# A change to a kernel

A Trainium2 kernel in raw Bass. Each change is traced through the code before it is run; then its result is given, and at the end why.

## The inputs

From the reference program:

~~~python
D_MODEL = 1024
BATCH = 1
SEQ = 1024
DEPTH = 2
DEC_BATCH = 1
DEC_SEQ = 64
PAST_LEN = 1024
CHUNK = 64
Q_BLOCK = 128
FOX_HEADS = 8
FOX_HD = 64
FOX_W = FOX_HEADS * FOX_HD
FOX_SCALE = FOX_HD ** -0.5
SWA_HEADS = 8
SWA_KV_HEADS = 2
SWA_GROUP = SWA_HEADS // SWA_KV_HEADS
SWA_HD = 64
SWA_W = SWA_HEADS * SWA_HD
SWA_KV_W = SWA_KV_HEADS * SWA_HD
SWA_SCALE = SWA_HD ** -0.5
SWA_WINDOW = 128
SWA_BACK_CHUNKS = SWA_WINDOW // CHUNK
SWA_KEEP = SWA_WINDOW
MIX_W = FOX_W + SWA_W
IN_SPLITS = (FOX_W, 2 * FOX_W, 3 * FOX_W, 3 * FOX_W + FOX_HEADS, 3 * FOX_W + FOX_HEADS + SWA_W, 3 * FOX_W + FOX_HEADS + SWA_W + SWA_KV_W)
IN_COLS = 3 * FOX_W + FOX_HEADS + SWA_W + 2 * SWA_KV_W
N_MEM = 256
MEM_HEADS = 4
MEM_HD = 128
MEM_W = MEM_HEADS * MEM_HD
MEM_SCALE = MEM_HD ** -0.5
D_FF = 2816
CONV_W = 3
ROPE_THETA = 10000.0
EPS = 1e-6
NEG = -1e30
kernel_name = 'hymba_fox_swa_sink_convglu_stream_step'
~~~

The reference program's inputs, by name, type and shape:

~~~text
x_prompt: float32 [1, 1024, 1024]
x_sample: float32 [1, 64, 1024]
mem_prompt: float32 [1, 256, 1024]
cache_fox_k: float32 [2, 1, 1024, 8, 64]
cache_fox_v: float32 [2, 1, 1024, 8, 64]
cache_fox_logf: float32 [2, 1, 1024, 8]
cache_swa_k: float32 [2, 1, 128, 2, 64]
cache_swa_v: float32 [2, 1, 128, 2, 64]
cache_mem_k: float32 [2, 1, 256, 4, 128]
cache_mem_v: float32 [2, 1, 256, 4, 128]
state_conv: float32 [2, 1, 2, 2816]
ln_mix: float32 [2, 1024]
w_in: float32 [2, 1024, 2312]
b_f: float32 [2, 8]
swa_sinks: float32 [2, 8]
w_out: float32 [2, 1024, 1024]
ln_mem: float32 [2, 1024]
ln_memtok: float32 [2, 1024]
w_mq: float32 [2, 1024, 512]
w_mk: float32 [2, 1024, 512]
w_mv: float32 [2, 1024, 512]
w_mo: float32 [2, 512, 1024]
ln_ffn: float32 [2, 1024]
w_up: float32 [2, 1024, 5632]
w_conv: float32 [2, 3, 2816]
b_conv: float32 [2, 2816]
w_down: float32 [2, 2816, 1024]
ln_final: float32 [1024]
~~~

## The kernel

This version passes the check below. Parts that the changes do not touch are left out, as marked.

~~~python
from contextlib import ExitStack, contextmanager
import numpy as np
import concourse.bass as bass
from concourse import mybir
F32 = mybir.dt.float32
F32R = mybir.dt.float32r
ACT = mybir.ActivationFunctionType
ALU = mybir.AluOpType
ds = bass.ds
DEPTH, D, SEQ, DEC, PAST = 2, 1024, 1024, 64, 1024
T = SEQ + DEC
KT = D // 128
FOX_H, HD = 8, 64
SWA_H, SWA_KV = 8, 2
PAIRS = FOX_H // 2
# ... lines 16 to 18 left out
NB = SEQ // 128
KEEP = 128
EPS = 1e-6
NEG = -1e30
CH = [(0, 384), (384, 768), (768, T)]
# ... lines 24 to 45 left out
    def at(self, kind, more=0, scale=1):
        value = self.n[kind] * scale + more
        for turn, per in self.loops:
            if per[kind]:
                value = turn * (per[kind] * scale) + value
        return value
# ... lines 52 to 65 left out
    def add(self, kind, k=1):
        self.n[kind] += k
# ... lines 68 to 74 left out
    before = dict(place.n)
# ... lines 76 to 78 left out
    place.n = dict(before)
# ... lines 80 to 83 left out
    place.n = {k: before[k] + turns * per[k] for k in before}
# ... lines 85 to 92 left out
def encoder_step(nc, xT, memT, slabs, layer_c, final_c, clogf, swa_tail_k, swa_tail_v,
                 o_y, o_fk, o_fv, o_lf, o_sk, o_sv, o_mk, o_mv, o_cv, o_tk, o_tv):
    ctx = ExitStack()
    with ctx:
        def sem(name):
            return ctx.enter_context(nc.semaphore(name))
        at = [(nc.sbuf_base + 31) // 32 * 32]
# ... lines 100 to 108 left out
        HH, HL = (sb(n, [128, KT, T], F32R) for n in ("HH", "HL"))
# ... lines 110 to 123 left out
        one = sb("one", [128, 1])
# ... lines 125 to 140 left out
        T32 = sb("T32", [128, T])
# ... lines 142 to 162 left out
        RX = here("RX", [128, T], F32, PR0 + 4 * 1536)
        MT = here("MT", [128, 2, MEM], F32, PR0 + 4 * 1536)
        QX = here("QX", [128, T], F32, U0 + 4 * T)
# ... lines 166 to 190 left out
        full = [sem("full0"), sem("full1")]
        free = [sem("free0"), sem("free1")]
        third_free = sem("third_free")
# ... lines 194 to 201 left out
        t32_out = sem("t32_out")
# ... lines 203 to 206 left out
        bias_in, trig_in, swap_in, roped = sem("bias_in"), sem("trig_in"), sem("swap_in"), sem("roped")
# ... lines 208 to 218 left out
        def over_tile(place, op, last_reader=False):
# ... lines 220 to 231 left out
        def fox_steps():
            steps = []
            order = []
            for h in (1, 0):
                for i in range(NB // 2):
                    order += [(h, NB - 1 - i), (1 - h, i)]
            for h, i in order:
                n = (i + 1) * 128
                tiles = [(j * 128, 128) for j in range(i + 1)]
                steps.append(dict(kind="fox", h=h, i=i, width=n, heads=1,
                                  pieces=[("set", 0, 0, n, XR[:, h, 0:n], big, None)],
                                  groups=[tiles[a:a + 4] for a in range(0, i + 1, 4)],
                                  outs=[(64 * h, 64, 0, 64 * h, i * 128, 128)], scale=FOX_SCALE))
            tiles = [(j * 128, 128) for j in range(PAST // 128)]
            steps.insert(0, dict(kind="fox_s", width=PAST + DEC, heads=1,
                              pieces=[("set", 0, 0, PAST, XR[:, 2, 0:PAST], big, None),
                                      ("group", 0, PAST, DEC, XR[:, 2, PAST:T], NM1, None)],
                              groups=[tiles[0:4], tiles[4:8], [(PAST, DEC)]],
                              outs=[(64 * h, 64, 64 * h, 64 * h, SEQ, DEC) for h in range(2)], scale=FOX_SCALE))
            return steps
        def swa_steps(pair):
            steps = []
            kv = 64 * (pair // 2)
            for i in range(NB):
                n = 128 if i == 0 else 256
                steps.append(dict(kind="swa", i=i, pair=pair, width=512, heads=2,
                                  pieces=[("set", 512 * h, 256 * h, n, band[:, 256 - n:256],
                                           NSK[:, 2 * pair + h:2 * pair + h + 1], 2 * pair + h) for h in range(2)],
                                  groups=[[(256 * h + 128 * j, 128) for h in range(2) for j in range(n // 128)]],
                                  outs=[(kv, 64, 128 * h, 64 * h, i * 128, 128) for h in range(2)], scale=FOX_SCALE))
            steps.insert(0, dict(kind="swa_s", pair=pair, width=KEEP + DEC, heads=1,
                              pieces=[("set", 0, 0, KEEP + DEC, zero[:, 0:KEEP + DEC],
                                       NSK[:, SWA_H + pair:SWA_H + pair + 1], SWA_H + pair)],
                              groups=[[(0, 128), (128, DEC)]],
                              outs=[(kv, 64, 64 * h, 64 * h, SEQ, DEC) for h in range(2)], scale=FOX_SCALE))
            return steps
        def mem_steps(head):
            steps = [dict(kind="mem", i=i, head=head, width=MEM, heads=1,
                          pieces=[("set", 0, 0, MEM, zero[:, 0:MEM], big, None)],
                          groups=[[(0, 128), (128, 128)]],
                          outs=[(0, 128, 0, 0, i * 128, 128)], scale=MEM_SCALE) for i in range(NB)]
            steps.insert(0, dict(kind="mem_s", head=head, width=MEM, heads=1,
                              pieces=[("set", 0, 0, MEM, zero[:, 0:MEM], big, None)],
                              groups=[[(0, 128), (128, 128)]],
                              outs=[(0, 128, 0, 0, SEQ, DEC)], scale=MEM_SCALE))
            return steps
        V_GROUPS = [[0, 1, 2], [3, 4], [5, 6], [7, 8]]
# ... lines 279 to 283 left out
        def _(sp):
# ... lines 285 to 291 left out
            with sp.Fori(1, DEPTH * N_SLABS // 4) as turn:
                for s in range(4):
                    sp.wait_ge(w_ready, turn * 4 + (s - 3))
                    sp.dma_start(RAW[:, s, :], slabs[ds(turn * 4 + s, 1)].rearrange("o p n -> p (o n)")).then_inc(raw_in[s], 16)
# ... lines 296 to 301 left out
            sp.wait_ge(t32_out, 16 + 16 * DEPTH * (2 * PAIRS + 1 + 2 * MEM_H))
            sp.wait_ge(co_out, 16 + 16 * DEPTH)
        @block.gpsimd
        def _(pool):
# ... lines 306 to 308 left out
            pool.memset(one[:], 1.0).then_inc(memset_ok, 1)
# ... lines 310 to 323 left out
        def _(pe0):
# ... lines 325 to 329 left out
            held_groups = []
            owed = []
            state = {"last": None, "bare": False}
            def mm(pe, *a, **k):
                ins = pe.matmul(*a, **k)
                state["last"], state["bare"] = ins, not owed
                if owed:
                    ins.then_inc(owed.pop(0), 1)
            def signal(s, now=False):
                if state["bare"]:
                    state["last"].then_inc(s, 1)
                    state["bare"] = False
                else:
                    assert not now
                    owed.append(s)
# ... lines 345 to 348 left out
            def at(s, c):
                return THIRD if c == 2 else s * 1024 + c * 512
            def products(pe, s, steps, chunks, first, last):
                for cs in ([c for c in (range(2), range(2, 3)) if c[0] < len(chunks)] if first else [range(3)]):
# ... lines 353 to 355 left out
                    for i, terms in enumerate(steps):
                        for k, (w, x) in enumerate(terms):
                            for c in cs:
                                if c < len(chunks):
                                    a, b = chunks[c]
                                    o = at(s, c)
                                    mm(pe, PS[:, o:o + b - a], w, x[:, a:b], start=(first and i == 0 and k == 0),
                                       stop=(last and i == len(steps) - 1 and k == len(terms) - 1))
            def done(s):
                signal(full[s], now=True)
                place.add("use")
# ... lines 367 to 371 left out
            def project(pe, xh, xl, chunks, fresh=None):
                s = claim(pe)
                for half in range(2):
                    slot = slab(pe)
                    for ks in ((0, 1), (2,), (3,)):
                        steps = []
                        for k in ks:
                            kt = half * 4 + k
                            if fresh is not None and k == ks[-1]:
                                pe.wait_ge(h_ready, place.at("ntile", fresh + kt + 1))
                            steps.append([(w[:, slot, k * 128:(k + 1) * 128], x[:, kt, :])
                                          for w, x in ((WH, xh), (WH, xl), (WL, xh))])
                        products(pe, s, steps, chunks, kt == 1, kt == KT - 1)
                    if half == 0:
                        signal(w_used, now=True)
                done(s)
                signal(w_used)
            def down(pe, b):
                slots = None
                for m in range(KT):
# ... lines 392 to 396 left out
                    if m % 4 < 3:
                        products(pe, s, steps, CH, True, True)
                    else:
                        products(pe, s, steps[:1], CH, True, False)
                        signal(w_used, now=True)
                        products(pe, s, steps[1:], CH, False, True)
# ... lines 403 to 405 left out
            def stat(pe, width):
                s = claim(pe)
                pe.wait_ge(stat_ready, place.at("norm", 1))
                products(pe, s, [[(mean_r[:], SH[:]), (mean_r[:], SL[:])]], CH if width == T else [(0, width)], True, True)
                done(s)
                place.add("norm")
            def value_tiles(pe, tiles_of, rows_of, back):
                place.add("use", -back)
                pe.wait_ge(free[place.bank_set()], place.set_count(2))
                place.add("use", back)
                for tiles in tiles_of:
                    wait_apart(pe, const_in, 80, [(g_free, place.at("group", 1))])
                    b = 6 + place.n["group"] % 2
                    for j, tile in enumerate(tiles):
                        rows = rows_of(tile)
                        mm(pe, PS[0:rows, b * 512 + j * 128:b * 512 + (j + 1) * 128],
# ... lines 422 to 427 stand in the diff
                def product(out, width, lh, ll, rh, rl, mask=None):
                    for a, b, last in ((lh, rh, False), (lh, rl, False), (ll, rh, True)):
                        for c in range(0, width, 512):
                            e = min(width, c + 512)
                            mm(pe, PS[:, out + c:out + e], a, b[:, c:e], start=(a is lh and b is rh),
                               stop=last and not (mask is not None and e == width))
                    if mask is not None:
                        n = mask.shape[1]
                        mm(pe, PS[:, out + width - n:out + width], ident_r[:], mask[:], start=False, stop=True)
                if st["kind"] == "fox":
# ... lines 438 to 450 left out
                elif st["kind"] == "swa_s":
                    slot = slab(pe)
                    held["v"] = slot
                    product(o, KEEP, QSH[:], QSL[:], WH[:, slot, 0:KEEP], WL[:, slot, 0:KEEP])
                    product(o + KEEP, DEC, QSH[:], QSL[:], KH[:, SEQ:T], KL[:, SEQ:T])
# ... lines 456 to 466 left out
                if st["kind"] == "fox_s":
                    signal(w_used)
                    signal(w_used)
                    pe.wait_ge(g_free, place.at("group", 1))
                    b = (6 + place.n["group"] % 2) * 512
                    product(b, DEC, QSH[:], QSL[:], KH[:, SEQ:T], KL[:, SEQ:T], tail_mask_r)
                    signal(g_full, now=True)
                    place.add("group")
            def transposes(pe, st, s):
                pe.wait_ge(p_ready, place.at("step", s + 1))
                for tiles in st["groups"]:
                    wait_apart(pe, const_in, 80, [(g_free, place.at("group", 1))])
                    b = 6 + place.n["group"] % 2
# ... lines 480 to 483 left out
                    held_groups.append(place.at("group", 3))
                    place.add("group")
                signal(p_used)
            def values(pe, st, s, ring, held):
# ... lines 488 to 491 left out
                for gi, tiles in enumerate(st["groups"]):
                    pe.wait_ge(g_free, held_groups[ring + gi])
# ... lines 494 to 497 left out
                    for j, (col, rows) in enumerate(tiles):
                        out, n, q0, first, last = o, 128, 0, tile == 0, tile == n_tiles - 1
# ... lines 500 to 503 left out
                        elif st["kind"] == "swa":
# ... lines 505 to 507 left out
                            out, first, last = o + 128 * h, tile % per == 0, tile % per == per - 1
                        elif st["kind"] == "swa_s":
                            if tile == 0:
                                v = [x[:, held["v"], KEEP:2 * KEEP] for x in (WH, WL)]
# ... lines 512 to 516 left out
                        else:
                            c = MEM + tile * 128
                            v = [x[:, held["v"], c:c + 128] for x in (WH, WL)]
                            n, q0 = DEC, 64
                        p = [x[0:rows, slot, j * 128 + q0:j * 128 + q0 + n] for x in (PTH, PTL)]
                        for a, b, k in ((0, 0, 0), (0, 1, 1), (1, 0, 2)):
                            mm(pe, PS[:, out:out + n], v[a], p[b], start=(first and k == 0), stop=(last and k == 2))
# ... lines 524 to 527 left out
                    if held_slot is not None:
# ... lines 529 to 531 left out
            def attention(pe, steps, hooks, ready=None):
                if ready:
                    pe.wait_ge(*ready)
                elif steps[0]["kind"] != "mem_s":
                    pe.wait_ge(attn_ready, place.at("attn", 1))
                    place.add("attn")
                held_groups.clear()
                rings = [0]
                for st in steps:
                    rings.append(rings[-1] + len(st["groups"]))
                held = {}
                for s in range(-1, len(steps) + 3):
                    if 2 <= s < len(steps) + 2:
                        transposes(pe, steps[s - 2], s - 2)
                    if s >= 3:
                        values(pe, steps[s - 3], s - 3, rings[s - 3], held)
                    if s in hooks:
                        hooks[s]()
                    if s + 1 < len(steps):
                        scores(pe, steps[s + 1], held)
                place.add("step", len(steps))
                place.add("ring", rings[-1])
            def own_values(tile):
                return 128 if tile < NB else DEC
            pe0.wait_ge(memset_ok, 4)
            stat(pe0, MEM)
            def layer(pe, l):
                stat(pe, T)
                project(pe, HH, HL, CH, fresh=0)
                place.add("ntile", KT)
# ... lines 562 to 583 stand in the diff
                for m in range(2 * MEM_H):
                    project(pe, MH, ML, [(0, MEM)], fresh=0)
                    if m == STAT_AT - 1:
                        stat(pe, T)
                    if m > MEM_H:
                        value_tiles(pe, [[0, 1]], lambda tile: 128, 2)
                value_tiles(pe, [[0, 1]], lambda tile: 128, 1)
                place.add("ntile", KT)
                ready = (free[place.bank_set()], place.set_count(2))
                project(pe, HH, HL, CH, fresh=0)
                for head in range(MEM_H):
                    attention(pe, mem_steps(head), {3: lambda: project(pe, HH, HL, CH)} if head < MEM_H - 1 else {},
# ... lines 596 to 601 left out
                def up(pe):
                    for _ in range(4):
                        project(pe, HH, HL, CH, fresh=0)
# ... lines 605 to 626 left out
        def wait_read(eng, place):
            eng.wait_ge(free[place.bank_set()], place.set_count(2))
        def wait_full(eng, place):
            eng.wait_ge(full[place.bank_set()], place.set_count(1))
# ... lines 631 to 635 left out
        def _(act0):
            place = Place()
            act0.sem_inc(t32_out, 16)
# ... lines 639 to 651 left out
            def fill_t32(act, width=T, last_reader=False):
                act.wait_ge(t32_out, place.at("store", 16, 16))
                if width == T:
                    ins = over_tile(place, lambda src, a, b: copy(act, like(T32, a, b), src), last_reader)
                else:
                    o = place.bank_set() * 1024
                    ins = copy(act, T32[:, 0:width], PS[:, o:o + width])
                return ins
            def store_t32(act, out, a, b):
                act.dma_start(out, T32[:, a:b]).then_inc(t32_out, 16)
                place.add("store")
            def group_hi(act, tiles_areas, out):
                act.wait_ge(g_full, place.at("group", 1))
                b = (6 + place.n["group"] % 2) * 512
                hi(act, [(out[0:rows, c:c + n], PS[0:rows, b + c:b + c + n]) for rows, c, n in tiles_areas])
                place.add("group")
            def value_groups(act, groups, rows_of, first=0):
                for tiles in groups:
                    areas = group_areas([(0, rows_of(t)) for t in tiles])
                    group_hi(act, areas, VH[:, (first + tiles[0]) * 128:])
# ... lines 672 to 679 left out
            def inverse_rms(act, out, width):
                wait_full(act, place)
                if width == T:
                    over_tile(place, lambda src, a, b: act.activation(like(out, a, b), src, ACT.Ln, bias=eps[:]),
                              last_reader=True)
# ... lines 685 to 690 left out
                place.add("use")
# ... lines 692 to 699 left out
            def attention(act, steps, r, hooks, each=None):
                n = len(steps)
                for s in range(n + 3):
                    if 2 <= s < n + 2:
                        for tiles in steps[s - 2]["groups"]:
                            act.wait_ge(pt_used, place.at("ring", 1))
                            slot = ring[0] % 3
                            group_hi(act, group_areas(tiles), PTH[:, slot, :])
                            ring[0] += 1
                            place.add("ring")
                    if s < n:
                        st = steps[s]
                        wait_read(act, place)
                        place.add("use")
                        if st["kind"] == "fox_s":
                            act.wait_ge(g_free, place.at("group", 3))
                            place.add("group")
                        for h, (a, b) in enumerate(step_areas(st)):
                            sink = st["pieces"][h][6]
                            if sink is not None:
                                act.activation(ES[:, s % 3, h:h + 1], NSK[:, sink:sink + 1], ACT.Exp,
                                               bias=NM[:, s % 3, h:h + 1], scale=-1.0)
                            p = probs(st, s % 3, a, b)
                            ins = act.activation(p, p, ACT.Exp,
                                                 bias=NM[:, s % 3, h:h + 1], scale=-1.0, accum_out=SM[:, s % 3, h:h + 1])
                        ins.then_inc(e_ready, 1)
                    if s >= 3:
                        act.wait_ge(o_full, place.at("step", s - 2))
                        hi(act, [(G0H[g:g + rows, r, t:t + m], PS[p:p + rows, OUTS + c:OUTS + c + m])
                                 for p, rows, c, g, t, m in steps[s - 3]["outs"]])
                    if each and 2 <= s < 2 + KT:
                        each(s - 2)
                    if s in hooks:
                        hooks[s]()
                place.add("step", n)
                ring[0] = 0
            ring = [0]
            def down(act, with_squares):
                for m in range(KT):
                    if with_squares:
                        dst = squares(act, m, lambda: wait_read(act, place))
                        act.activation(dst[:], XT[:, m, :], ACT.Square).then_inc(sq_ready, 1)
# ... lines 742 to 756 stand in the diff
                dst = squares(act0, m, lambda: None)
                act0.activation(dst[:, 0:MEM], MR[:, m, :], ACT.Square).then_inc(sq_ready, 1)
            split_sums(act0, MEM)
            inverse_rms(act0, RM, MEM)
            for m in range(KT):
                dst = squares(act0, m, lambda: act0.wait_ge(x_in[m], 16))
                act0.activation(dst[:], XT[:, m, :], ACT.Square).then_inc(sq_ready, 1)
            split_sums(act0, T)
            def layer(act, l):
                wait_all_read(act, place)
                act.dma_start(LC[:], layer_c[ds(l, 1)].rearrange("o p n -> p (o n)")).then_inc(lc_in, 16)
                act.dma_start(CLF[:], clogf[ds(l, 1)].rearrange("o p n -> p (o n)")).then_inc(lc_in, 16)
                inverse_rms(act, PR[:, 0, :], T)
                normalised_hi(act, HH, lambda kt: PR[:, 1 + kt % 2, :])
                act.wait_ge(lc_in, place.at("layer", 32, 32))
                wait_full(act, place)
                over_tile(place, lambda src, a, b: act.activation(like(FZ, a, b), src[0:8], ACT.Identity,
                                                                  bias=LC[0:8, C_BF:C_BF + 1]), last_reader=True)
                wait_read(act, place)
                place.add("use")
                wait_own(act, act.activation(FA[:], FZ[:], ACT.Abs))
                wait_own(act, act.activation(FA[:], FA[:], ACT.Exp, scale=-1.0))
                act.activation(FA[:], FA[:], ACT.Ln, bias=one[0:8, :]).then_inc(ln_done, 1)
                act.wait_ge(lf_ready, place.at("layer", 1))
                act.dma_start(o_lf[ds(l, 1)].rearrange("o p n -> p (o n)"), FL[:]).then_inc(lf_out, 16)
                act.wait_ge(c_ready, place.at("layer", 1))
                act.dma_start(decays, C8[:]).then_inc(c_stored, 16)
                def fox(act, turn):
                    def biases(pair):
# ... lines 786 to 788 left out
                        for h in range(2):
                            row = decays[ds(pair * 2 + h, 1), :]
                            act.dma_start(XR[:, h, 0:SEQ], row[:, 0:SEQ].to_broadcast([128, SEQ])).then_inc(bias_in, 16)
                            act.dma_start(XR[64 * h:64 * h + 64, 2, :], row[:, SEQ:N_C8].to_broadcast([64, T])).then_inc(bias_in, 16)
                    def keys(pair):
                        wait_full(act, place)
                        fill_t32(act).then_inc(act_self, 1)
# ... lines 796 to 798 left out
                        store_t32(act, o_fk[ds(l * PAIRS + pair, 1)].rearrange("o p n -> p (o n)"), 0, T)
                        place.add("use")
                    def queries():
                        wait_full(act, place)
                        hi_tile(act, QH)
                        place.add("use")
                    def value_tile(pair):
                        wait_full(act, place)
                        fill_t32(act, last_reader=True)
                        wait_read(act, place)
                        place.add("use")
                        store_t32(act, o_fv[ds(l * PAIRS + pair, 1)].rearrange("o p n -> p (o n)"), 0, T)
                    def value_hook():
                        value_groups(act, V_GROUPS, lambda t: 128 if t < NB else DEC)
                    def next_keys():
                        biases(turn * 2 + 1)
                        keys(turn * 2 + 1)
                    keys(turn * 2)
                    queries()
                    biases(turn * 2)
                    n = len(fox_steps())
                    attention(act, fox_steps(), 0, {1: lambda: value_tile(turn * 2), 2: value_hook,
                                                    n - 1: next_keys, n: queries})
                    attention(act, fox_steps(), 1, {1: lambda: value_tile(turn * 2 + 1), 2: value_hook})
                    down(act, False)
                repeat(act, place, 2, fox)
# ... lines 825 to 860 stand in the diff
                    if pair % 2:
                        down(act, last)
                def norm_tile(kt):
                    tile_hi(act, HH, lambda kt: PR[:, 1 + kt % 2, :], kt)
                for m in range(2 * MEM_H):
                    wait_full(act, place)
                    ins = fill_t32(act, MEM)
                    o = place.bank_set() * 1024
                    h = m % MEM_H
                    out = (o_mk if m < MEM_H else o_mv)[ds(l * MEM_H + h, 1)].rearrange("o p n -> p (o n)")
# ... lines 871 to 878 left out
                    place.add("use")
                    store_t32(act, out, 0, MEM)
                    if m >= MEM_H:
                        value_groups(act, [[0, 1]], lambda t: 128, first=2 * h)
# ... lines 883 to 889 left out
                def memory_queries(head):
                    wait_full(act, place)
                    hi_tile(act, QUERIES[head % 2][0])
                    place.add("use")
                memory_queries(0)
                for head in range(MEM_H):
                    attention(act, mem_steps(head), head % 2,
# ... lines 897 to 900 left out
                normalised_hi(act, HH, lambda kt: PR[:, 1 + kt % 2, :])
                act.wait_ge(co_out, place.at("layer", 16, 16))
                act.wait_ge(t32_out, place.at("store", 16, 16))
                def gates(act, f, g):
                    for r in range(2):
# ... lines 906 to 908 left out
                        copy(act, CO[:, ds((f + r) * 4, 2)], PS[:, THIRD + SEQ - 770:THIRD + SEQ - 768])
                        copy(act, CO[:, ds((f + r) * 4 + 2, 2)], PS[:, THIRD + T - 770:THIRD + T - 768])
                        copy(act, GP[:, r, 770:2 + SEQ], PS[:, THIRD:THIRD + SEQ - 768])
                        copy(act, GP[:, r, SEQ + 4:T + 4], PS[:, THIRD + SEQ - 768:THIRD + T - 768]).then_inc(third_free, 1)
                        copy(act, GP[:, r, 2:770].rearrange("p (c n) -> p c n", c=2), parts(s)[1][0]).then_inc(free[s], 1)
                        copy(act, GP[:, r, SEQ + 2:SEQ + 4], LC[:, ds((f + r) * 2 + C_STATE, 2)]).then_inc(gate_ready, 1)
                        place.add("use")
# ... lines 916 to 918 left out
                        place.add("use")
                        hi(act, [(GH[g][:, r, 0:SEQ], YY[:, r, 0:SEQ]), (GH[g][:, r, SEQ:T], YY[:, r, SEQ + 2:T + 2])])
# ... lines 921 to 927 left out
                act.dma_start(o_cv[ds(l, 1)].rearrange("o p n -> p (o n)"), CO[:]).then_inc(co_out, 16)
# ... lines 929 to 936 left out
        def _(dve0):
# ... lines 938 to 963 left out
            def lo_tile(dve, low, high):
# ... lines 965 to 968 left out
                over_tile(place, part, last_reader=True)
                place.add("use")
            def group_lo(dve, areas, low, high):
                b = (6 + place.n["group"] % 2) * 512
                lo(dve, [(low[0:rows, c:c + n], PS[0:rows, b + c:b + c + n], high[0:rows, c:c + n]) for rows, c, n in areas])\
                    .then_inc(g_free, 1)
                place.add("group")
            def value_groups(dve, groups, rows_of, first=0):
                for tiles in groups:
                    areas = group_areas([(0, rows_of(t)) for t in tiles])
                    c = (first + tiles[0]) * 128
                    group_lo(dve, areas, VL[:, c:], VH[:, c:])
            def sample_queries(dve):
                wait_all_read(dve, place)
                for out, src in ((QSH, QH), (QSL, QL)):
                    for h in range(2):
                        r = slice(64 * h, 64 * h + 64)
                        ins = dve.tensor_copy(out[r, r], src[r, SEQ:T].bitcast(F32))
# ... lines 987 to 995 left out
            def await_rms(dve):
                place.add("use")
# ... lines 998 to 1013 left out
            def attention(dve, steps, r, hooks, each=None, each_lo=None):
                n = len(steps)
                def norm(j):
# ... lines 1017 to 1019 left out
                    if st["pieces"][0][6] is not None:
# ... lines 1021 to 1026 left out
                for s in range(n + 3):
                    if s < n:
# ... lines 1029 to 1031 left out
                        if s == 0 and st["kind"] == "fox_s":
                            place.add("bias")
                            waits.append((bias_in, place.at("bias", 0, 64)))
                        if s >= 3:
                            waits.append((p_used, place.at("step", s + 1)))
                        wait_apart(dve, memset_ok, 4, waits)
                        heads = 0
                        for j, (where, c, p, m, bias, start, _) in enumerate(st["pieces"]):
                            if where == "set":
                                src, sig = PS[:, o + c:o + c + m], free[place.bank_set()]
                            else:
                                g = (6 + place.n["group"] % 2) * 512
                                wait_apart(dve, memset_ok, 4, [(g_full, place.at("group", 1)),
                                                               (free[place.bank_set()], place.set_count(2))])
                                src, sig = PS[:, g:g + m], g_free
                                place.add("group")
# ... lines 1048 to 1054 left out
                        place.add("use")
# ... lines 1056 to 1069 left out
                    if s in hooks:
                        hooks[s]()
# ... lines 1072 to 1074 left out
            def down(dve, with_squares):
                wait_all_read(dve, place)
                for m in range(KT):
                    wait_full(dve, place)
                    over_tile(place, lambda src, a, b: dve.tensor_tensor(like(XT[:, m, :], a, b), src,
                                                                         like(XT[:, m, :], a, b), ALU.add), last_reader=True)
                    place.add("use")
# ... lines 1082 to 1086 left out
            def rope_product(dve, out, table):
                dve.wait_ge(trig_in, place.at("layer", 32, 32))
                dve.wait_ge(swap_in, place.at("rope", 64, 64))
                dve.tensor_tensor(out[:], out[:], XR[:, table, :], ALU.mult).then_inc(dve_self, 1)
                place.add("self")
            def rope_sum(dve, out, base):
                dve.wait_ge(dve_self, place.at("self"))
                dve.tensor_tensor(out, RX[:], base[:], ALU.add).then_inc(roped, 1)
                place.add("rope")
            def rotate(dve, out, base):
                place.add("use")
                rope_product(dve, base, 0)
                rope_product(dve, RX, 1)
                rope_sum(dve, out, base)
# ... lines 1101 to 1107 left out
            def layer(dve, l):
                await_rms(dve)
                dve.wait_ge(lc_in, place.at("layer", 32, 32))
                normalised(dve, lambda kt: XT[:, kt, :], LC[:, C_MIX:C_MIX + KT], PR[:, 0, :],
                           lambda kt: PR[:, 1 + kt % 2, :], HH, HL)
                dve.tensor_scalar(NSK[:], LC[:, C_SINK:C_STATE], -1.0, None, ALU.mult)
                dve.wait_ge(ln_done, place.at("layer", 1))
                place.add("use")
# ... lines 1116 to 1118 left out
                dve.tensor_tensor_scan(C8[:, 0:SEQ], one[0:8, :].to_broadcast([8, SEQ]), FL[:, 0:SEQ], 0.0, ALU.mult, ALU.add)
                wait_own(dve, dve.tensor_tensor_scan(C8[:, SEQ:SEQ + PAST], one[0:8, :].to_broadcast([8, PAST]), CLF[:], 0.0,
                                                     ALU.mult, ALU.add))
                wait_own(dve, dve.tensor_tensor_scan(C8[:, SEQ + PAST:N_C8], one[0:8, :].to_broadcast([8, DEC]), FL[:, SEQ:T],
                                                     C8[:, SEQ + PAST - 1:SEQ + PAST], ALU.mult, ALU.add))
                dve.tensor_scalar(C8[:], C8[:], -1.0 / FOX_SCALE, None, ALU.mult).then_inc(c_ready, 1)
                def fox(dve, turn):
# ... lines 1126 to 1129 left out
                        sample_queries(dve)
                    def skip_values():
                        place.add("use")
                    def value_hook():
                        value_groups(dve, V_GROUPS, lambda t: 128 if t < NB else DEC)
                    keys()
                    queries()
                    n = len(fox_steps())
                    attention(dve, fox_steps(), 0, {1: skip_values, 2: value_hook, n - 1: keys, n: queries})
                    attention(dve, fox_steps(), 1, {1: skip_values, 2: value_hook})
# ... lines 1140 to 1152 stand in the diff
                    dve.wait_ge(roped, place.at("rope"))
# ... lines 1154 to 1170 stand in the diff
                        place.add("ntile", KT)
                    if pair % 2:
                        down(dve, last)
                def norm_scaled(kt):
                    tile_scaled(dve, lambda kt: XT[:, kt, :], LC[:, C_MEM:C_MEM + KT], PR[:, 0, :],
                                lambda kt: PR[:, 1 + kt % 2, :], kt)
                def norm_lo(kt):
                    tile_lo(dve, lambda kt: PR[:, 1 + kt % 2, :], HH, HL, kt)
                for m in range(2 * MEM_H):
                    h = m % MEM_H
                    if m > STAT_AT:
                        norm_lo(m - STAT_AT - 1)
                    if m < MEM_H:
# ... lines 1184 to 1186 left out
                        place.add("use")
                    else:
                        place.add("use")
                        value_groups(dve, [[0, 1]], lambda t: 128, first=2 * h)
# ... lines 1191 to 1202 left out
                for head in range(MEM_H):
                    attention(dve, mem_steps(head), head % 2,
# ... lines 1205 to 1208 left out
                normalised(dve, lambda kt: XT[:, kt, :], LC[:, C_FFN:C_FFN + KT], PR[:, 0, :],
                           lambda kt: PR[:, 1 + kt % 2, :], HH, HL)
# ... lines 1211 to 1213 left out
                def gates(dve, f, g):
                    for r in range(2):
                        dve.wait_ge(gate_ready, place.at("glu", r + 1))
                        w = [LC[:, ds((f + r) * 3 + (C_CONV + j), 1)] for j in range(3)]
                        y = YY[:, r, 0:T + 2]
                        wait_own(dve, dve.tensor_scalar(y, GP[:, r, 0:T + 2], w[0], LC[:, ds((f + r) + C_BCONV, 1)],
# ... lines 1220 to 1222 left out
                        place.add("use")
# ... lines 1224 to 1227 left out
                        y3, y4 = YY[:, r, 768:SEQ], YY[:, r, SEQ + 2:T + 2]
                        dve.tensor_tensor(y3, PS[:, THIRD:THIRD + SEQ - 768], y3, ALU.mult)
                        dve.tensor_tensor(y4, PS[:, THIRD + SEQ - 768:THIRD + T - 768], y4, ALU.mult).then_inc(third_free, 1)
                        dve.tensor_tensor(y2, parts(s)[1][0], y2, ALU.mult).then_inc(free[s], 1)
                        place.add("use")
                        lo(dve, [(GL[g][:, r, 0:SEQ], YY[:, r, 0:SEQ], GH[g][:, r, 0:SEQ]),
                                 (GL[g][:, r, SEQ:T], YY[:, r, SEQ + 2:T + 2], GH[g][:, r, SEQ:T])]).then_inc(glu_ready, 1)
# ... lines 1235 to 1248 left out
def _in_blocks(w):
    return w.reshape(2, 4, 128, 128).transpose(0, 2, 1, 3).reshape(2, 128, HALF)
def _out_blocks(w2):
    return w2.reshape(2, 128, 2, HALF).transpose(2, 0, 1, 3).reshape(4, 128, HALF)
def _layer_slabs(x, l):
    w_in = x["w_in"][l]
    fox = FOX_H * HD
    f0, s0 = 3 * fox, 3 * fox + FOX_H
    k0, v0 = s0 + SWA_H * HD, s0 + SWA_H * HD + SWA_KV * HD
    out = [_in_blocks(np.tile(w_in[:, f0:s0], (1, 16)))]
    w_out = x["w_out"][l].reshape(8, 128, D)
    ck, cv = x["cache_fox_k"][l, 0], x["cache_fox_v"][l, 0]
    def fox_part(a, p):
        return _in_blocks(w_in[:, a * fox + p * 128:a * fox + (p + 1) * 128])
    for p in range(PAIRS):
        if p % 2 == 0:
            out += [fox_part(1, p), fox_part(0, p)]
        kp = ck[:, 2 * p:2 * p + 2].reshape(PAST, 128)
        vp = cv[:, 2 * p:2 * p + 2].reshape(PAST, 128)
        out.append(kp.T.reshape(128, 2, HALF).transpose(1, 0, 2))
        out.append(fox_part(2, p))
# ... lines 1270 to 1280 stand in the diff
        out += window_queries(p + 1)
        if p % 2:
            out.append(_out_blocks(w_out[PAIRS + p - 1:PAIRS + p + 1]))
    for w in (x["w_mk"][l], x["w_mv"][l]):
        for m in range(MEM_H):
            out.append(_in_blocks(w[:, m * 128:(m + 1) * 128]))
    w_mo = x["w_mo"][l].reshape(MEM_H, 128, D)
    def memory_queries(m):
        return [_in_blocks(x["w_mq"][l][:, m * 128:(m + 1) * 128])] if m < MEM_H else []
    out += memory_queries(0)
    for m in range(MEM_H):
        mk, mv = x["cache_mem_k"][l, 0, :, m], x["cache_mem_v"][l, 0, :, m]
        out.append(np.concatenate([mk.T, mv.reshape(2, 128, 128).transpose(1, 0, 2).reshape(128, 256)], 1)[None])
        out += memory_queries(m + 1)
        if m % 2:
            out.append(_out_blocks(w_mo[m - 1:m + 1]))
    w_up, w_down = x["w_up"][l], x["w_down"][l].reshape(FT, 128, D)
    def up(g):
        for f in (2 * g, 2 * g + 1):
            out.append(_in_blocks(w_up[:, f * 128:(f + 1) * 128]))
            out.append(_in_blocks(w_up[:, FF + f * 128:FF + (f + 1) * 128]))
    up(0)
    for g in range(1, FT // 2):
        up(g)
        out.append(_out_blocks(w_down[2 * g - 2:2 * g]))
    out.append(_out_blocks(w_down[FT - 2:FT]))
    out.append(np.zeros((2, 128, HALF), np.float32))
# ... lines 1308 to 1310 left out
def _layer_constants(x, l):
# ... lines 1312 to 1314 left out
    c.append(x["w_conv"][l].reshape(3, FT, 128).transpose(2, 1, 0).reshape(128, 3 * FT))
    c.append(columns(x["b_conv"][l]))
    c.append(np.tile(x["b_f"][l], 16)[:, None])
    sinks = x["swa_sinks"][l]
    c.append(np.broadcast_to(sinks, (128, SWA_H)))
    c.append(np.repeat(sinks.reshape(PAIRS, 2).T, 64, axis=0))
    c.append(x["state_conv"][l, 0].reshape(2, FT, 128).transpose(2, 1, 0).reshape(128, 2 * FT))
    return np.concatenate(c, 1)
_OUTS = [("y", (128, KT, T)), ("fk", (DEPTH * PAIRS, 128, T)), ("fv", (DEPTH * PAIRS, 128, T)),
         ("lf", (DEPTH, 8, T)), ("sk", (DEPTH, 128, KEEP + DEC)), ("sv", (DEPTH, 128, KEEP + DEC)),
         ("mk", (DEPTH * MEM_H, 128, MEM)), ("mv", (DEPTH * MEM_H, 128, MEM)), ("cv", (DEPTH, 128, FT * 4)),
         ("tk", (DEPTH, KEEP - DEC, 128)), ("tv", (DEPTH, KEEP - DEC, 128))]
def kernel(**inputs):
# ... lines 1328 to 1334 left out
    data = {
# ... lines 1336 to 1341 left out
        "swa_tail_k": x["cache_swa_k"][:, 0, DEC:].reshape(DEPTH, KEEP - DEC, 128),
        "swa_tail_v": x["cache_swa_v"][:, 0, DEC:].reshape(DEPTH, KEEP - DEC, 128),
# ... lines 1344 to 1346 left out
    for name, a in data.items():
        a = np.ascontiguousarray(a)
        arrays[f"in_{name}"] = a
        args.append(nc.dram_tensor(f"in_{name}", a.shape, _mybir.dt.from_np(a.dtype), kind="ExternalInput").ap())
    for name, shape in _OUTS:
        args.append(nc.dram_tensor(f"out_{name}", shape, _mybir.dt.float32, kind="ExternalOutput").ap())
# ... lines 1353 to 1358 left out
    prompt, sample = slice(0, SEQ), slice(SEQ, T)
# ... lines 1360 to 1362 left out
    def window(tail, own):
        a = np.concatenate([tail, own.transpose(0, 2, 1)[:, KEEP:]], 1)
        return a.reshape(DEPTH, 1, KEEP, SWA_KV, HD)
    return (y[None, prompt], y[None, sample],
            heads(got["fk"], FOX_H, HD, prompt), heads(got["fv"], FOX_H, HD, prompt), lf[:, None, prompt],
            heads(got["sk"], SWA_KV, HD, slice(0, KEEP)), heads(got["sv"], SWA_KV, HD, slice(0, KEEP)),
# ... lines 1369 to 1371 left out
~~~

## The check

Each version is built for the chip and then run in the instruction-level simulator with its race detector on. The run must end, and the outputs must be finite and agree with the reference within bounds. A version can fail by a data race, a semaphore race, a deadlock, NaN or inf, wrong values, a read of memory that it has not written, or a refusal by the build. The simulator fills memory that was never written with NaN and refuses most reads of bytes that still belong to an earlier tile.

## Change 1, to the kernel above

~~~diff
--- before.py
+++ after.py
@@ -422,6 +422,9 @@
                            T32[:, tile * 128:tile * 128 + rows], ident[:], start=True, stop=True)
                     signal(g_full, now=True)
                     place.add("group")
+            def value_hook(pe, back):
+                value_tiles(pe, V_GROUPS, own_values, back)
+                held_groups[:] = [place.at("group", 2)] * len(held_groups)
             def scores(pe, st, held):
                 s = claim(pe)
                 o = s * 1024
@@ -562,22 +565,22 @@
                 def fox(pe, turn):
                     def one():
                         project(pe, HH, HL, CH)
-                    def value_hook():
-                        value_tiles(pe, V_GROUPS, own_values, 2)
                     one()
                     one()
                     n = len(fox_steps())
-                    attention(pe, fox_steps(), {1: one, 2: value_hook, n - 1: one, n: one})
-                    attention(pe, fox_steps(), {1: one, 2: value_hook})
+                    attention(pe, fox_steps(), {1: one, 2: lambda: value_hook(pe, 2), n - 1: one, n: one})
+                    attention(pe, fox_steps(), {1: one, 2: lambda: value_hook(pe, 2)})
                     pe.wait_ge(o_free, place.at("step", 1))
                     down(pe, 0)
                 repeat(pe, place, 2, fox)
                 project(pe, HH, HL, CH)
                 project(pe, HH, HL, CH)
                 project(pe, HH, HL, CH)
-                value_tiles(pe, V_GROUPS, own_values, 2)
                 for pair in range(PAIRS):
-                    attention(pe, swa_steps(pair), {3: lambda: project(pe, HH, HL, CH)} if pair < PAIRS - 1 else {})
+                    hooks = {3: lambda: project(pe, HH, HL, CH)} if pair < PAIRS - 1 else {}
+                    if pair == 0:
+                        hooks[2] = lambda: value_hook(pe, 4)
+                    attention(pe, swa_steps(pair), hooks)
                     if pair % 2:
                         pe.wait_ge(o_free, place.at("step", 1))
                         down(pe, 0)
@@ -742,15 +745,18 @@
                     place.add("use")
                 if with_squares:
                     split_sums(act, T)
-            def rope_tile(act, base):
+            def rope_fill(act, base):
+                if base is T32:
+                    act.wait_ge(t32_out, place.at("store", 16, 16))
                 wait_full(act, place)
                 over_tile(place, lambda src, a, b: copy(act, like(base, a, b), src), last_reader=True)
                 wait_read(act, place)
-                for g in range(4):
+                place.add("use")
+                place.add("rope")
+            def rope_swap(act, base, quarters=range(4)):
+                for g in quarters:
                     p, w = 32 * g, 32 * (g ^ 1)
                     act.dma_start(RX[p:p + 32, :], base[w:w + 32, :]).then_inc(swap_in, 16)
-                place.add("use")
-                place.add("rope")
             act0.wait_ge(memset_ok, 4)
             act0.wait_ge(mem_in, 16)
             for m in range(KT):
@@ -825,36 +831,41 @@
                 wait_all_read(act, place)
                 act.dma_start(XR[:, 0, :], cos_t).then_inc(trig_in, 16)
                 act.dma_start(XR[:, 1, :], sin_t).then_inc(trig_in, 16)
-                act.wait_ge(t32_out, place.at("store", 16, 16))
-                rope_tile(act, T32)
+                rope_fill(act, T32)
+                rope_swap(act, T32)
                 act.wait_ge(roped, place.at("rope"))
                 act.dma_start(o_sk[ds(l, 1)].rearrange("o p n -> p (o n)"), XR[:, 2, SEQ - KEEP:T]).then_inc(k32_out, 16)
-                wait_full(act, place)
-                fill_t32(act, last_reader=True)
-                wait_read(act, place)
-                place.add("use")
-                store_t32(act, o_sv[ds(l, 1)].rearrange("o p n -> p (o n)"), SEQ - KEEP, T)
-                rope_tile(act, QX)
-                value_groups(act, V_GROUPS, lambda t: 128 if t < NB else DEC)
+                def window_values():
+                    wait_full(act, place)
+                    fill_t32(act, last_reader=True)
+                    wait_read(act, place)
+                    place.add("use")
+                    store_t32(act, o_sv[ds(l, 1)].rearrange("o p n -> p (o n)"), SEQ - KEEP, T)
                 def query_parts(pair):
                     if pair % 2 == 0:
                         act.wait_ge(t32_out, place.at("store", 16, 16))
-                        if pair:
-                            act.wait_ge(roped, place.at("rope"))
+                        act.wait_ge(roped, place.at("rope"))
                         g = 64 * (pair // 2)
                         copy(act, T32[0:64, :], XR[g:g + 64, 2, :])
                         wait_own(act, copy(act, T32[64:128, :], XR[g:g + 64, 2, :]))
                         hi(act, [(KH[:], T32[:])])
+                    if pair == 0:
+                        rope_fill(act, QX)
+                        rope_swap(act, QX)
                     act.wait_ge(roped, place.at("rope"))
                     hi(act, [(QH[:], RX[:])])
                     if pair == PAIRS - 1:
                         act.wait_ge(k32_out, place.at("layer", 16, 16))
                         act.dma_start(MR[:, :, :], memT).then_inc(mem_in, 16)
                 query_parts(0)
+                window_values()
                 for pair in range(PAIRS):
                     last = pair == PAIRS - 1
-                    attention(act, swa_steps(pair), pair % 2, {} if last else
-                              {3: lambda: rope_tile(act, T32), NB: lambda: query_parts(pair + 1)},
+                    hooks = {} if last else {3: lambda: rope_fill(act, T32), 4: lambda: rope_swap(act, T32, (0, 1)),
+                                             5: lambda: rope_swap(act, T32, (2, 3)), NB: lambda: query_parts(pair + 1)}
+                    if pair == 0:
+                        hooks[2] = lambda: value_groups(act, V_GROUPS, lambda t: 128 if t < NB else DEC)
+                    attention(act, swa_steps(pair), pair % 2, hooks,
                               each=(lambda kt: tile_hi(act, MH, lambda kt: MT[:, kt % 2, :], kt)) if last else None)
                     if last:
                         place.add("ntile", KT)
@@ -1140,13 +1151,11 @@
                     down(dve, False)
                 repeat(dve, place, 2, fox)
                 rotate(dve, XR[:, 2, :], T32)
-                place.add("use")
-                place.add("use")
-                value_groups(dve, V_GROUPS, lambda t: 128 if t < NB else DEC)
                 def query_parts(pair):
                     if pair % 2 == 0:
                         lo(dve, [(KL[:], T32[:], KH[:])])
                     if pair == 0:
+                        place.add("use")
                         rope_product(dve, QX, 0)
                         rope_product(dve, RX, 1)
                         rope_sum(dve, RX[:], QX)
@@ -1154,17 +1163,20 @@
                     wait_own(dve, lo(dve, [(QL[:], RX[:], QH[:])]))
                     sample_queries(dve)
                 def rope_hooks():
-                    return {3: lambda: place.add("use"), 4: lambda: rope_product(dve, T32, 0),
-                            5: lambda: rope_product(dve, RX, 1), 6: lambda: rope_sum(dve, RX[:], T32)}
+                    return {3: lambda: place.add("use"), 5: lambda: rope_product(dve, T32, 0),
+                            6: lambda: rope_product(dve, RX, 1), 7: lambda: rope_sum(dve, RX[:], T32)}
                 def token_tile(kt):
                     if kt == 0:
                         dve.wait_ge(mem_in, place.at("layer", 32, 16))
                     tile_scaled(dve, lambda kt: MR[:, kt, :], LC[:, C_TOK:C_TOK + KT], RM[:], lambda kt: MT[:, kt % 2, :], kt)
                 query_parts(0)
+                place.add("use")
                 for pair in range(PAIRS):
                     last = pair == PAIRS - 1
-                    attention(dve, swa_steps(pair), pair % 2,
-                              {} if last else rope_hooks() | {NB: lambda: query_parts(pair + 1)},
+                    hooks = {} if last else rope_hooks() | {NB: lambda: query_parts(pair + 1)}
+                    if pair == 0:
+                        hooks[2] = lambda: value_groups(dve, V_GROUPS, lambda t: 128 if t < NB else DEC)
+                    attention(dve, swa_steps(pair), pair % 2, hooks,
                               each=token_tile if last else None,
                               each_lo=lambda kt: tile_lo(dve, lambda kt: MT[:, kt % 2, :], MH, ML, kt))
                     if last:
@@ -1270,11 +1282,11 @@
         out.append(vp.reshape(2, 4, 128, 128).transpose(0, 2, 1, 3).reshape(2, 128, HALF))
         out += [fox_part(1, p + 1), fox_part(0, p + 1)] if p % 2 == 0 else [_out_blocks(w_out[p - 1:p + 1])]
     out.append(_in_blocks(w_in[:, k0:v0]))
-    out.append(_in_blocks(w_in[:, v0:v0 + 128]))
     sk, sv = x["cache_swa_k"][l, 0], x["cache_swa_v"][l, 0]
     def window_queries(p):
         return [_in_blocks(w_in[:, s0 + p * 128:s0 + (p + 1) * 128])] if p < PAIRS else []
     out += window_queries(0)
+    out.append(_in_blocks(w_in[:, v0:v0 + 128]))
     for p in range(PAIRS):
         kt = sk[:, p // 2].T
         out.append(np.concatenate([np.concatenate([kt, kt]), sv.reshape(KEEP, 128), np.zeros((128, 256), np.float32)], 1)[None])
~~~

### Trace

1. Hunks in order.
 - PE: a shared `value_hook(pe, back)` runs `value_tiles` (T32, PSUM banks 6/7, `g_free`, `g_full`) and rewrites `held_groups`.
 - PE `layer`: fox calls the shared hook with back 2. The window value transposes move from before `swa_steps` to hook 2 of pair 0, with back 4.
 - ACT: `rope_tile` splits into `rope_fill` (T32 or QX, `use`, `rope`, a `t32_out` wait) and `rope_swap` (RX, `swap_in`).
 - ACT window part: the order becomes key, query, value. `window_values` follows `query_parts(0)`, swaps sit at hooks 4 and 5, and value groups at hook 2.
 - DVE: bookkeeping of `use` changes, value groups move to hook 2, and rope work moves to hooks 5, 6, 7.
 - Host: the value slab pair moves after the first query slab pair.

2. Slab order. PE consumes three `project` calls, then one slab in `scores` of `swa_s`. The host now appends k, `window_queries(0)`, v, then the concatenated cache slab. ACT consumes the results as `rope_fill(T32)` = k, `rope_fill(QX)` = q, `window_values` = v. All three agree.

3. `use` counts, with k at u.
 - PE: k=u, q=u+1, v=u+2, scores(0)=u+3 at s=-1, scores(1)=u+4, scores(2)=u+5 at s=1. At hook 2 the count is u+6, and back 4 gives u+2, the value projection.
 - DVE: `rotate` adds one, `query_parts(0)` adds one, and the bare `place.add("use")` adds one, so attention starts at u+3.
 - ACT: two from `rope_fill`, one from `window_values`, so u+3.
 - At s=3, PE issues project (u+7) after scores(3)=u+6. ACT takes step 3 and then hook 3; DVE adds at hook 3. No engine drifts.

4. Does PE read T32 before the value data is there? The wait is `free[...]` at the count of u+2. `window_values` calls `fill_t32(act, last_reader=True)`, whose last copy signals it. ACT is strict FIFO. Closed by that wait.

5. Does `window_values` overwrite T32 while DVE still reads it in `lo(dve, [(KL[:], T32[:], KH[:])])`? This is the new danger: T32 holds the duplicated keys, and v is now written right after. ACT's `fill_t32` waits only on `t32_out` and `full`. Before it, however, `query_parts(0)` runs `act.wait_ge(roped, place.at("rope"))` after `rope_fill(act, QX)` has added to `rope`. DVE raises `roped` to that value in `rope_sum(dve, RX[:], QX)`, which is issued after the KL `lo`; the Vector queue is strict FIFO and `rope_sum` additionally waits for the rope products. The KL read is finished. ACT's own read in `hi(KH)` is one that the KL `lo` waits for, so the same `roped` wait covers it.

6. Earlier T32 uses. `query_parts(0)` writes T32 after `roped` for k, hence after DVE's product read. That product waited `swap_in` of 64 more, so the swap DMAs that read T32 had landed. RX likewise: its second set of swaps is issued after `roped` for k, so DVE's read of RX is over.

7. Later T32 overwrite. At pair 0 hook 3, `rope_fill(act, T32)` could collide with the `o_sv` store or PE's transposes. The new `act.wait_ge(t32_out, ...)` covers the store. `wait_full` covers PE: the project at PE's s=3 follows the hook 2 transposes, and the Trainium skill on TensorE states that matmuls complete in program order.

8. VH/VL before values. Group n waits `g_free >= n+1`, so `g_free` starts from 2 and group n finished means n+3. Suppose swa_s is group g. Then V groups are g+1..g+4 and the count is g+5. `place.at("group", 2)` gives g+7 = (g+4)+3, exactly the last V group done. `values` of step 0 at s=3 waits it; without it the single group of step 1 would only wait g+6. Step 0's tile 1 reads the sample tile, which lies in that last group. The list has one entry at that time, so the replacement has the right length. In fox it has three entries, all raised likewise and never lowered.

9. Signal helper. `transposes` leaves `p_used` owed. The first V matmul takes it; the group has three tiles, so the last one is bare and `signal(g_full, now=True)` does not assert. Groups of two have nothing owed. The `w_used` owed by project v waits for the first matmul of scores(0), which needs one slab. The other half's `w_used` was already signalled with `now=True`. No starvation follows from the printed lines.

10. hi/lo pairing and groups. ACT order: KH, QH, then swa_s group, then four V groups. DVE order: KL, QL, with V groups at its hook 2. DVE's own group-lo line is in a left-out part, but fox already interleaves the same hooks at s=2. PE emits transposes(0) and then the V groups, the same order.

11. Deadlock at the new rope timing. DVE hook 5 runs `rope_product(dve, T32, 0)`, waiting for all four swaps, the last two from ACT hook 5. ACT reaching hook 5 needs free for step 5 (DVE s=5, before its hook), g_full of step 3, and `o_full` of step 2. PE values(2) needs the group of step 2, handled at s=4. None needs DVE past hook 5. `rope_sum` at hook 7 precedes ACT's `roped` wait at hook 8. `n` is 9, so hook 8 runs.

12. In-place T32 product at hook 5 against swaps 2 and 3: the `swap_in` wait is the full 64*(rope+1), so partial DMA completion cannot pass it. RX during swaps: the window probabilities use 3 slots of 512 fp32 = 1536 words and RX starts at `PR0 + 4 * 1536`, so they do not touch it. The last QL read of RX precedes this attention's DVE work, which gates ACT.

13. `sample_queries` keeps `wait_all_read`, now covering k and q rather than k, v and q. Both follow every earlier PE read of QSH in PE order. Enough.
 QX coexisted with KH, KL and T32 before, so moving its fill opens no alias visible here; the definition of U0's other tenants is left out.

14. Weighing. No fault is found. The riskiest new access is the value fill of T32 over DVE's key read; it is closed by the `roped` wait inside `query_parts(0)`. Second is VH/VL, closed by the rewritten `held_groups`. The forecast is a pass, with the left-out DVE attention lines as residual doubt.

Verdict before the run: it passes the check (chance of passing: 86 in 100).

### Result

The version passed the check.

## Why change 1 passed

A near version failed with a data race:

~~~text
RaceCondition: Single-core race (core 0)
WRITE(T32_87) without proper synchronization with prior op READ(T32_87) that updates t32_out to 160, but this WRITE only waited on t32_out >= 144. The prior op is SDMA packets on HWDGE queue of Activation (qActDynamicHW) engines 0,1,2,3,4,5,6,7,8,9,10,11,12,13,14,15 (#39 on engine 0).
[cut]
~~~

From that version to this one:

~~~diff
--- before.py
+++ after.py
@@ -747,4 +747,6 @@
                     split_sums(act, T)
             def rope_fill(act, base):
+                if base is T32:
+                    act.wait_ge(t32_out, place.at("store", 16, 16))
                 wait_full(act, place)
                 over_tile(place, lambda src, a, b: copy(act, like(base, a, b), src), last_reader=True)
@@ -830,5 +832,4 @@
                 act.dma_start(XR[:, 0, :], cos_t).then_inc(trig_in, 16)
                 act.dma_start(XR[:, 1, :], sin_t).then_inc(trig_in, 16)
-                act.wait_ge(t32_out, place.at("store", 16, 16))
                 rope_fill(act, T32)
                 rope_swap(act, T32)
~~~

The move puts the value fill and the `o_sv` store after the `t32_out` wait in `query_parts(0)`. `window_values` copies v into T32 and stores from it. The next T32 write is `rope_fill(act, T32)` at ACT hook 3 of pair 0. Previously the store stood before that wait.

The count starts at 16. Two fox turns issue four T32 stores each, so `place.at("store", 16, 16)` is 16 + 8·16 = 144 before `window_values` and 160 after its store. Up to the hook 3 fill, the near version waited before the key fill, in `query_parts(0)` and in the `fill_t32` of `window_values`, each time at 144 and before the store. Its message says exactly this: the store raises `t32_out` to 160, the WRITE waited on 144. The message names no instruction for the WRITE; the hook 3 fill is likely.

In this version `if base is T32:` with its wait runs at every `rope_fill` of T32, so hook 3 waits for 160. ACT queue order cannot replace it, because the transfer reads T32 after being issued. The Trainium skill on DMA makes the full completion count the ordering an author has; the message shows the checker requires it.

Two other T32 readers are closed: DVE's KL read by the `roped` wait after `rope_fill(act, QX)`, and PE's transposes by `wait_full` on the later projection.

On a chip. No chip run of this version is shown, and a pass in the simulator leaves that open.

The trace in hindsight. The forecast was right. Step 7 decided it: it names the `o_sv` store against hook 3 and quotes the new wait, though without the values 144 and 160. Step 14 ranks other accesses as riskier, while the near run broke at the one step 7 closed.

Step 8's "the single group of step 1 would only wait g+6" holds for the `g_free` wait before its transposes, not for its entry in `held_groups`. Step 1's group is g+5, so `place.at("group", 3)` records g+8. The weak entry without the hook's rewrite is step 0's, g+3, where g+7 is needed.

Step 12's "3 slots of 512 fp32" rests on the left-out layout of `probs`, and step 13's "Enough" on the left-out `wait_all_read`. The pass settles both doubts for the simulator only, and likewise the left-out DVE attention lines.

To carry over. When a fill and the DMA store that reads it move past an existing completion wait, recompute that semaphore's value at the next write of the buffer, including writes made inside hooks of a later loop.
